# A change to a kernel

A Trainium2 kernel in raw Bass. Each change is traced through the code before it is run; then its result is given, and at the end why.

## The inputs

From the reference program:

~~~python
D_MODEL = 2048
BATCH = 1
SEQ = 256
DEPTH = 2
MIX = D_MODEL
D_MLA = MIX // 2
D_CONV = MIX - D_MLA
N_HEADS = 8
NOPE_DIM = 128
ROPE_DIM = 64
V_DIM = D_MLA // N_HEADS
QK_DIM = NOPE_DIM + ROPE_DIM
Q_LORA = 512
KV_LORA = 256
ROPE_THETA = 10000.0
Q_BLOCK = 128
CONV_K = 31
IN_COLS = Q_LORA + KV_LORA + ROPE_DIM + D_MLA + 2 * D_CONV + D_CONV
EPS = 1e-6
DEPTH_2 = 1
GRID_W = 64
D_MIX = D_MODEL
NH_A = 4
DH_A = D_MIX // 2 // NH_A
W_A = NH_A * DH_A
NH_B = 8
DH_B = (D_MIX - W_A) // NH_B
W_B = NH_B * DH_B
CHUNK = 64
WIN_ROWS_MAX = 8
WIN_COLS = 16
D_FF = ((8 * D_MODEL // 3 + 255) // 256) * 256
CONV_W = 3
N_MOD = 6
N_GATES = 4 * NH_A
IN_SIZES = (W_A, W_A, W_A, W_A, N_GATES, W_B, W_B, W_B)
IN_COLS_2 = sum(IN_SIZES)
IN_SPLITS = tuple(int(s) for s in np.cumsum(IN_SIZES)[:-1])
_drawn_inputs = setup_inputs
def setup_inputs(seed=0):
    out = dict(first_inputs(seed))
    for name, value in second_inputs(seed + 1).items():
        if name != "x":
            out[name + "_2"] = value
    return out
def setup_inputs(seed=0):
    import zlib
    import numpy as np
    out = dict(_drawn_inputs(seed))
    spreads = {}
    factors = {'ada_b': 2.794,
     'q_lat_g': 8.0,
     'kv_lat_g': 3.987,
     'q_norm_g': 8.0,
     'k_norm_g': 8.0,
     'glu_b': 8.0,
     'dw_b': 5.653,
     'conv_ln_g': 3.042,
     'conv_ln_b': 8.0,
     'b_pw': 5.612,
     'g_norm1_2': 8.0,
     'g_head_a_2': 45.2,
     'rpb_2': 8.0,
     'g_norm2_2': 8.0,
     'conv_b_2': 23.698,
     'g_final_2': 8.595}
    for name, (base, spread) in spreads.items():
        noise = np.random.default_rng([zlib.crc32(name.encode()), seed]).standard_normal(out[name].shape)
        drawn = base * np.exp(spread * noise) if base else spread * noise
        out[name] = __import__('jax').numpy.asarray(drawn.astype(out[name].dtype))
    for name, factor in factors.items():
        out[name] = (out[name] * factor).astype(out[name].dtype)
    return out
~~~

## The kernel

This version passes the check below. Parts that the changes do not touch are left out, as marked.

~~~python
from contextlib import ExitStack
import math
import concourse.bass as bass
from concourse import mybir
F32 = mybir.dt.float32
F32R = mybir.dt.float32r
I32 = mybir.dt.int32
ALU = mybir.AluOpType
ACT = mybir.ActivationFunctionType
AX_X = mybir.AxisListType.X
P = 128
T = 256
# ... lines 13 to 16 left out
NH = 8
# ... lines 18 to 23 left out
NHA, DHA = 4, 256
DFF = 5632
FT = DFF // P
GRID = 64
ROWS = T // GRID
WIN_ROWS, WIN_COLS = 8, 16
EPS = 1e-6
# ... lines 31 to 92 left out
def program(nc, a, out):
    ctx = ExitStack()
    base = -(-nc.sbuf_base // 32) * 32
    with ctx:
        def at(name, kb, shape, dt=F32):
            return nc.alloc_sbuf_tensor_at(name, shape, dt, offset=base + int(kb * 1024))
        def sem(name):
            return ctx.enter_context(nc.semaphore(name))
# ... lines 101 to 119 left out
        mod = at("mod", 115.25, [P, 12, KT])
# ... lines 121 to 123 left out
        eps_t = at("eps_t", 118 + 64 / 1024, [P, 1])
# ... lines 125 to 186 left out
        bias = at("bias", B1 + 32, [P, 2, NH, ROWS, GRID])
# ... lines 188 to 192 left out
        va_tok = at("va_tok", B1 + 32, [P, TT, NHA, DHA + 1])
# ... lines 194 to 198 left out
        g_T = at("g_T", B1 + 40 + 32 / 1024, [4 * NHA, T])
        f_row = at("f_row", B1 + 41 + 32 / 1024, [NHA, 2, T])
        l_row = at("l_row", B1 + 43 + 32 / 1024, [NHA, 2, T])
        b_row = at("b_row", B1 + 45 + 32 / 1024, [NHA, 2, T])
        one_row = at("one_row", B1 + 47 + 32 / 1024, [NHA, T])
        g_bias = at("g_bias", B1 + 48 + 64 / 1024, [NHA, 4])
        m_row = at("m_row", B1 + 56.5, [NHA, 2, 2, T])
        i_row = at("i_row", 116, [NHA, 2, T])
        m_spread = at("m_spread", B1 + 48.5, [P, NHA, 2, T])
        a_col = at("a_col", B1 + 60.5, [P, 2, TT, NHA])
        floor_col = at("floor_col", B1 + 60.5 + 64 / 1024, [P, 2, TT, NHA])
        den = at("den", 96 + 128 / 1024, [P, 2, TT])
        hss = at("hss", 96 + 160 / 1024, [P, TT])
        hroot = at("hroot", 96 + 192 / 1024, [P, TT])
        decay = at("decay", 97, [P, 2, TT, T])
        h_tok = at("h_tok", 101, [P, TT, DHA])
        wts = at("wts", 103, [P, 2, TT, T])
        h_part = at("h_part", 107, [P, TT, DHA])
        h_norm = at("h_norm", 109, [P, TT, DHA])
# ... lines 218 to 235 left out
        rows_dram = nc.dram_tensor("rows_dram", [3, NHA, 2, T], F32).ap()
# ... lines 237 to 276 left out
        u_done = sem("u_done")
        conv_tap = sem("conv_tap")
        ln_squared = sem("ln_squared")
        ln_scaled = sem("ln_scaled")
        un_ready = sem("un_ready")
        qk_squared = sem("qk_squared")
        q_squared = sem("q_squared")
        k_rotated = sem("k_rotated")
        k_rope_out = sem("k_rope_out")
        qk_ss = sem("qk_ss")
        qk_std = sem("qk_std")
        qk_ready = sem("qk_ready")
        k_inverse = sem("k_inverse")
        k_scaled = sem("k_scaled")
        scores_ready = sem("scores_ready")
        max_ready = sem("max_ready")
        exp_ready = sem("exp_ready")
        p_ready = sem("p_ready")
        pt_ready = sem("pt_ready")
        pt_out = sem("pt_out")
        o_ready = sem("o_ready")
        o_read = sem("o_read")
        mix_hi_done = sem("mix_hi_done")
        mix_ready = sem("mix_ready")
        dve_step = sem("dve_step")
        act_step = sem("act_step")
        pool_step = sem("pool_step")
        pad_stored = sem("pad_stored")
        bias_loaded = sem("bias_loaded")
        bias_masked = sem("bias_masked")
        rows_ready = sem("rows_ready")
        soft_ready = sem("soft_ready")
        rows_done = sem("rows_done")
        rows_stored = sem("rows_stored")
        rows_spread = sem("rows_spread")
        scores_done = sem("scores_done")
        decay_in = sem("decay_in")
        decay_done = sem("decay_done")
        wts_ready = sem("wts_ready")
        num_read = sem("num_read")
# ... lines 317 to 324 stand in the diff
        glu_out = sem("glu_out")
        G_hi_done = sem("G_hi_done")
        G_ready = sem("G_ready")
        stored = sem("stored")
        gate_bias_loaded = sem("gate_bias_loaded")
        ones_row_done = sem("ones_row_done")
        va_ones = sem("va_ones")
        floor_done = sem("floor_done")
        num_ready = sem("num_ready")
        rope_padded = sem("rope_padded")
        glu_tap = sem("glu_tap")
        gate_stored = sem("gate_stored")
        rows_loaded = sem("rows_loaded")
        x_done = sem("x_done")
        row_squared = sem("row_squared")
        row_root = sem("row_root")
        row_gained = sem("row_gained")
        row_scale = sem("row_scale")
        y_scaled = sem("y_scaled")
        y_last = sem("y_last")
        full = [(k, UK) for k in range(0, KT, UK)]
        prods = []
        def product(*args, **kw):
            g = Product(*args, **kw)
            if prods:
                g.u0 = prods[-1].u0 + prods[-1].blocks * len(prods[-1].units)
                g.b0 = prods[-1].b0 + prods[-1].blocks
                g.unsplit = prods[-1].unsplit + prods[-1].native * prods[-1].blocks * len(prods[-1].units)
            prods.append(g)
            return g
        def plain(start):
            return lambda i, k, B: start + (i * B + k) * CB
        O_ROPE, O_GATE = QLORA + KVLORA, QLORA + KVLORA + ROPE
        O_U, O_CG = O_GATE + DC, O_GATE + 3 * DC
        G = {}
        for l in range(LAYERS):
            wi = a["w_in"][l]
            if l == 0:
                first = G["first"] = product("first", wi, QUARTERS, CB, full, QUARTERS, "a", h_hi, h_lo, plain(0))
            else:
# ... lines 365 to 385 left out
        O_QB = O_G + 4 * NHA
# ... lines 387 to 390 left out
        G["mg"] = product("mg", w2, 1, 4 * NHA, full, 1, "s", h_hi, h_lo, plain(O_G))
# ... lines 392 to 415 left out
        after = {id(g): n for g, n in zip(prods, prods[1:] + [None])}
        PA, PB, PC = 236, 348, 476
# ... lines 418 to 556 left out
        def _(sp):
# ... lines 558 to 581 left out
            def load(g, i, k, before=None, _=None, __=None):
                if g is G["upa"] and before[0] is not g:
                    sp.wait_ge(hA_ready, NHA)
# ... lines 585 to 613 left out
        def _(pool):
            steps = [0]
            def link(ins):
                steps[0] += 1
                ins.then_inc(pool_step, 1)
                pool.wait_ge(pool_step, steps[0])
# ... lines 620 to 623 left out
            pool.memset(eps_t[:], EPS)
            pool.memset(ones[:], 1.0).then_inc(ones_done, 1)
            link(pool.memset(causal[:], 0.0))
# ... lines 627 to 640 left out
            for l in range(LAYERS):
# ... lines 642 to 644 left out
                link(pool.memset(qrT[ROPE:P], 0.0))
# ... lines 646 to 651 left out
            link(pool.memset(lower[:], 0.0))
# ... lines 653 to 657 left out
            link(pool.memset(zrow[:], 0.0))
            pool.dma_start(rpb_pad, zrow[0:nrow, 0:PAD]).then_inc(pad_stored, 16)
            pool.wait_ge(pad_stored, 16)
            mid = GRID - WIN_COLS
            pool.dma_start(rpb_pad[:, mid:mid + 2 * WIN_COLS - 1],
                           a["rpb_2"][0].rearrange("h r c -> (h r) c")).then_inc(pad_stored, 16)
            pool.wait_ge(pad_stored, 32)
            for r in range(ROWS):
                g0 = GRID * (r % 2)
                for h in range(NH):
                    src = bass.AP(rpb_pad.tensor, (h * (2 * WIN_ROWS - 1) + WIN_ROWS - 1 - r) * PAD,
                                  [[1, GRID], [PAD, ROWS], [1, GRID]])
                    pool.dma_start(bias[g0:g0 + GRID, r // 2, h], src).then_inc(bias_loaded, 16)
            pool.wait_ge(bias_loaded, 16 * ROWS * NH)
            every = bias[:].rearrange("p t h r c -> p (t h r) c")
            nv, near, outer = 2 * NH * ROWS, WIN_COLS // 2, GRID - WIN_COLS
            for g0 in range(0, P, GRID):
                left = every[g0:g0 + GRID, :, 0:outer]
                link(pool.affine_select(out=left, in_=left, compare_op=ALU.is_ge, fill=FAR,
                                        base=near - (GRID - 1), pattern=[[0, nv], [1, outer]],
                                        channel_multiplier=1))
                right = every[g0:g0 + GRID, :, WIN_COLS:GRID]
                ins = pool.affine_select(out=right, in_=right, compare_op=ALU.is_ge, fill=FAR,
                                        base=(GRID - 1) + near - 1 - WIN_COLS,
                                        pattern=[[0, nv], [-1, outer]], channel_multiplier=-1)
                ins.then_inc(bias_masked, 1)
            pool.wait_ge(o_read, NH * 3)
            pool.dma_start(g_bias[:], a["b_gates_2"][0].rearrange("(k r) -> r k", r=NHA),
                           allow_slow_non_contiguous=True).then_inc(gate_bias_loaded, 16)
            pool.memset(one_row[:], 1.0).then_inc(ones_row_done, 1)
            pool.memset(va_tok[:, :, :, DHA:DHA + 1], 1.0).then_inc(va_ones, 1)
            pool.wait_ge(rows_done, 1)
            pool.dma_start(rows_dram[0], i_row[:]).then_inc(rows_stored, 16)
            for x in range(2):
                pool.dma_start(rows_dram[1 + x], m_row[:, :, x, :]).then_inc(rows_stored, 16)
            pool.wait_ge(rows_stored, 48)
            pool.dma_start(m_spread[:], rows_dram[1].partition_broadcast(P)).then_inc(rows_spread, 16)
            for d in range(2):
                for x, col in ((0, a_col), (2, floor_col)):
                    for t in range(TT):
                        pool.dma_start(col[:, d, t, :], rows_dram[x, :, d, t * P:(t + 1) * P].rearrange("h p -> p h"),
                                       allow_slow_non_contiguous=True).then_inc(rows_spread, 16)
            pool.wait_ge(gap_summed, 3)
            pool.memset(acc_of(GAP_MOD[3] + 1)[:], 0.0).then_inc(ada_zeroed, 1)
            pool.wait_ge(stat_read, USE["mod11"] + 1)
            pool.dma_start(gate_dram.rearrange("(m p) -> p m", p=P), mod[:, 11, :],
                           allow_slow_non_contiguous=True).then_inc(gate_stored, 16)
            pool.wait_ge(gate_stored, 16)
            wait_out(pool, G["upb"])
            pool.dma_start(gate_row[:], gate_dram.partition_broadcast(P)).then_inc(rows_loaded, 16)
            pool.dma_start(final_row[:], a["g_final_2"].partition_broadcast(P)).then_inc(rows_loaded, 16)
        @block.scalar
        def _(act):
            steps = [0]
            def link(ins):
                steps[0] += 1
                ins.then_inc(act_step, 1)
                act.wait_ge(act_step, steps[0])
            for n, v in enumerate((a["c"], a["c_2"])):
                act.dma_start(c_raw[:, n, :], v[0].rearrange("(k j) -> k j", j=AU).unsqueeze(1).to_broadcast(
                    [DM // AU, CB2, AU])).then_inc(c_loaded, 16)
            act.dma_start(c16_raw[:], a["c"][0].rearrange("(k j) -> k j", j=FROWS)).then_inc(c_loaded, 16)
            act.dma_start(x_tok[:], a["x"][0].rearrange("(t p) n -> p t n", p=P)).then_inc(x_loaded, 16)
            par_dmas = []
            for s, vs in enumerate(par_sources):
                r = 0
                for v in vs:
                    par_dmas.append((v, v.shape[0] // P, s, r))
                    r += v.shape[0] // P
            def par_load(v, n, s, r, done):
                act.dma_start(par_rows[r:r + n, s, :], v.rearrange("(r p) -> r p", p=P)).then_inc(done, 16)
            for x in par_dmas[0:2]:
                par_load(*x, first_loaded)
            act.wait_ge(c_loaded, 48)
            act.activation(c_act[:], c_raw[:], ACT.Silu).then_inc(silu_done, 1)
            act.activation(c16[:], c16_raw[:].unsqueeze(2).to_broadcast([P, FROWS, SUM_COLS]), ACT.Silu).then_inc(c16_done, 1)
            act.dma_start(inv_freq[:], a["inv_freq"].partition_broadcast(P)).then_inc(rope_loaded, 16)
            act.dma_start(pos_i[:], a["positions"][0].rearrange("(t p) -> p t", p=P),
                          allow_slow_non_contiguous=True).then_inc(rope_loaded, 16)
            for x in par_dmas[2:PAR_EARLY]:
                par_load(*x, const_loaded)
            def late_consts(part):
                for x in (par_dmas[PAR_EARLY:PAR_SPLIT], par_dmas[PAR_SPLIT:])[part]:
                    par_load(*x, const_loaded)
                if part == 0:
                    return
                for l in range(LAYERS):
# ... lines 745 to 747 left out
            def tr_copy(n, dst, gain=1.0):
# ... lines 749 to 755 left out
                act.activation(dst, src, ACT.Copy, scale=gain).then_inc(tr_read, 1)
# ... lines 757 to 775 left out
            def halves(g, dst, func, bias_of=None, view=lambda x: x, beside=None):
                def finish(i, k):
                    wait_full(act, g, i, k)
                    for q in range(2):
                        kw = {} if bias_of is None else {"bias": bias_of(i, k, q)}
# ... lines 781 to 789 left out
            def norm_root(r, buf):
                if r == 0:
                    act.wait_ge(tr_read, X_TR + 8)
                    for t in range(KT):
                        act.activation(buf[:, t, :], xT[:, t, :], ACT.Square).then_inc(sq_ready, 1)
# ... lines 795 to 798 left out
                act.activation(dst, src, ACT.Sqrt, scale=1.0 / DM, bias=eps_t[:]).then_inc(stat_read, 1)
            def norm(r, buf, shift):
                if r:
                    norm_root(r, buf)
                if shift is not None:
                    for t in range(KT):
                        act.wait_ge(t_ready, KT * r + t + 1)
                        act.activation(h_hi[:, t, :], buf[:, t, :], ACT.Identity,
                                       bias=mod[:, shift, t:t + 1]).then_inc(h_hi_ready, 1)
            def squares(g, r):
                def of_block(i, k):
                    for q in range(2):
                        wait_read(act, g, i, k, q)
                        act.activation(sq_of[r][:, k % 2, q, :], tile_of(xT, i, k, q, g.body),
                                       ACT.Square).then_inc(sq_ready, 1)
                late = g.body == g.blocks
                def finish(i, k):
                    if k == 0 and isinstance(i, int):
                        act.activation(pos_f[:, 0:1], eps_t[:], ACT.Sqrt)
# ... lines 818 to 820 left out
            def attention(at_, lg, pt):
                def stage(_, s):
                    h = s - 1
                    if 0 <= h < NH:
# ... lines 825 to 827 left out
                        for t in range(TT):
                            ins = act.activation(lg[:, b, t, :], lg[:, b, t, :], ACT.Exp, bias=negmax[:, b, t:t + 1],
                                                 accum_out=sums[:, b, t:t + 1])
# ... lines 831 to 863 left out
            for qt in range(QUARTERS):
                for b in range(4):
                    first_high(qt, b)
                for t in range(KQ * qt, KQ * (qt + 1)):
                    act.wait_ge(t_ready, t + 1)
                    act.activation(h_hi[:, t, :], scr[:, t, :], ACT.Identity, bias=mod[:, 0, t:t + 1]).then_inc(h_hi_ready, 1)
# ... lines 870 to 879 left out
            for l in range(LAYERS):
                p0 = 118 * l
                if l == 0:
                    wait_out(act, first)
                    act.activation(lat_sq[:], lat[:], ACT.Square).then_inc(lat_squared, 1)
                else:
# ... lines 886 to 889 left out
                    act.activation(lat_sq[:], lat[:], ACT.Square).then_inc(lat_squared, 1)
                    narrow(G["krope", l], kropeT)
                def gate_of_u(i, k, g, l=l, p0=p0):
# ... lines 893 to 897 left out
                    for q in range(2):
                        ins = act.activation(sig[:, q, :], half(g, k, q), ACT.Sigmoid,
                                             bias=par[:, bass.ds(pair * 2 + p0 + 78 + q + (4 if g is G["ub", l] else 0), 1)])
                        freed(ins, g, k)
                def latent_root(_, v, l=l):
                    if v == ROOT_STEP:
                        stat_wait(act, f"lat{l}")
                        for s, n in enumerate((QLORA, KVLORA)):
                            ins = act.activation(root[:, s * TT:(s + 1) * TT], stat[:, s * TT:(s + 1) * TT], ACT.Sqrt, scale=1.0 / n,
                                                 bias=eps_t[:])
# ... lines 908 to 914 left out
                def kv_out(i, k, g=g):
                    wait_full(act, g, i, k)
                    for q in range(2):
                        src = half(g, k, q)
                        act.activation(k_sq[:, q * NH + k, 0:NOPE], src[:, 0:NOPE], ACT.Square, accum_out=ss[:, 0, q * NH + k:q * NH + k + 1])
# ... lines 920 to 922 left out
                for t in range(TT):
                    ins = act.activation(k_sq[:, t, NOPE:QK], krope[:, t, :], ACT.Square, accum_out=ss_rope[:, t:t + 1])
                ins.then_inc(qk_squared, 1)
                act.wait_ge(stat_read, USE[f"mean{l}"] + 1)
                act.activation(ln_sq[:], conv[:], ACT.Square).then_inc(ln_squared, 1)
                def qk_root(s):
                    act.activation(ss[:, s, :], ss[:, s, :], ACT.Sqrt, scale=1.0 / QK,
                                   bias=eps_t[:]).then_inc(qk_std, 1)
                def channel_norm(_, n, l=l, p0=p0):
                    if n == VAR_STEP + 1:
                        stat_wait(act, f"var{l}")
                        act.activation(rstd[:, 0, :], stat[:, 0:T], ACT.Sqrt, scale=1.0 / DC,
                                       bias=eps_t[:]).then_inc(stat_read, 1)
                    if n == VAR_STEP + 3:
                        for c in range(CT):
                            if c % 4 == 0:
                                act.wait_ge(ln_scaled, 2 * l + c // 4 + 1)
                            act.activation(conv[:, c, :], conv[:, c, :], ACT.Silu, scale=par[:, p0 + 94 + c:p0 + 95 + c],
                                           bias=par[:, p0 + 102 + c:p0 + 103 + c]).then_inc(un_ready, 1)
# ... lines 942 to 947 left out
                def q_out(i, k, g=g, l=l):
# ... lines 949 to 951 left out
                    for q in range(2):
                        src = half(g, k, q)
                        for j in range(2):
                            n = q * NH + 2 * k + j
                            ins = act.activation(q_sq[:, 2 * q + j, :], src[:, j * QK:(j + 1) * QK], ACT.Square,
                                                 accum_out=ss[:, 1, n:n + 1])
# ... lines 958 to 966 left out
                for t in range(TT):
                    for h in range(NH):
                        ins = act.activation(k_tok[:, t, h, :], k_tok[:, t, h, :], ACT.Copy,
                                             scale=ss[:, 0, t * NH + h:t * NH + h + 1])
# ... lines 971 to 990 left out
            halves(G["qb"], lambda i, k, q: flip(tile_of(qbT, i, k, q, 2))[:, :, ::-1], ACT.Copy, view=flip)
            halves(G["kb"], lambda i, k, q: tile_of(kbT, i, k, q, 2), ACT.Copy)
            halves(G["vb"], lambda i, k, q: vb_tok[:, q, bass.ds(i * (2 * CB) + k * CB, CB)], ACT.Copy)
            attend = attention(2, logit2, probT2)
            halves(G["qa"], lambda i, k, q: tile_of(qaT, i, k, q, 4), ACT.Copy, beside=attend)
            act.wait_ge(o_read, NH * 3)
            narrow(G["mg"], g_T)
            def gate_inputs(_, s):
                if s != ROWS_STEP:
                    return
                act.wait_ge(rows_ready, 1)
                act.wait_ge(gate_bias_loaded, 16)
                for d in range(2):
                    act.activation(i_row[:, d, :], bankT[0:NHA, d * T:(d + 1) * T], ACT.Identity,
                                   bias=g_bias[:, 2 * d:2 * d + 1])
                    ins = act.activation(f_row[:, d, :], bankS[0:NHA, d * T:(d + 1) * T], ACT.Identity,
                                         bias=g_bias[:, 2 * d + 1:2 * d + 2])
                link(ins)
                link(act.activation(l_row[:], f_row[:], ACT.Abs))
                link(act.activation(l_row[:], l_row[:], ACT.Exp, scale=-1.0))
                act.activation(l_row[:], l_row[:], ACT.Ln, bias=1.0).then_inc(soft_ready, 1)
            halves(G["ka"], lambda i, k, q: tile_of(kaT, i, k, q, 4), ACT.Copy, beside=gate_inputs)
            halves(G["va"], lambda i, k, q: va_tok[:, q, bass.ds(i * 2 + k, 1), 0:DHA].rearrange("p a b -> p (a b)"), ACT.Copy)
            act.wait_ge(rows_done, 1)
            def queries_high(_, s):
                if s in QB_STEPS:
                    j = 4 * QB_STEPS.index(s)
                    split_hi(qbT[:, j:j + 4, :], qb_hi[:, j:j + 4, :])
            halves(G["oa"], lambda i, k, q: tile_of(oaT, i, k, q, 4), ACT.Sigmoid, beside=queries_high)
            def head_decay(n, h):
                d = n % 2
                act.wait_ge(decay_in, n + 1)
                for t in range(TT):
                    ins = act.activation(decay[:, d, t, :], decay[:, d, t, :], ACT.Exp, bias=a_col[:, d, t, h:h + 1])
                ins.then_inc(decay_done, 1)
            def head_part(h):
                act.wait_ge(den_done, h + 1)
                for t in range(TT):
                    ins = act.activation(h_part[:, t, :], num_banks[0][t][:, 0:DHA], ACT.Copy,
                                         scale=den[:, 0, t:t + 1])
                ins.then_inc(part_done, 1)
            def head_root(h):
                act.wait_ge(num_read, h + 1)
# ... lines 1034 to 1042 stand in the diff
                    ins = act.activation(h_norm[:, t, :], h_tok[:, t, :], ACT.Copy, scale=hroot[:, t:t + 1])
                ins.then_inc(head_normed, 1)
            def head_high(h):
                act.wait_ge(hA_ready, h + 1)
                split_hi(hA[:, 2 * h:2 * h + 2, :], hA_hi[:, 2 * h:2 * h + 2, :])
            def mlstm(_, s):
                if s == 0:
                    act.wait_ge(rows_spread, ROWS_SPREAD)
                    act.activation(floor_col[:], floor_col[:], ACT.Exp, scale=-1.0).then_inc(floor_done, 1)
                h, step = divmod(s, 3)
                if step == 0:
                    if 1 <= h <= NHA:
                        head_part(h - 1)
                    if h < NHA:
                        head_decay(2 * h, h)
# ... lines 1058 to 1068 stand in the diff
            squares(G["out2a"], 3)
            norm(3, scr2, 9)
            def glu_act(i, k, g, i0):
                for q in range(2):
                    if k == 0:
                        wait_read(act, g, i, 0, q)
                        act.activation(glu[:, q, :], glu[:, q, :], ACT.Gelu,
                                       bias=par[:, bass.ds(i * 2 + 2 * i0 + PB + 40 + q, 1)]).then_inc(glu_out, 1)
                    else:
                        wait_read(act, g, i, 1, q)
                        act.activation(tile_of(G_hi, i, 0, q, 1, 2 * i0), glu[:, q, :], ACT.Copy).then_inc(G_hi_done, 1)
            ahead(act, G["upa"], prep, lambda i, k: glu_act(i, k, G["upa"], 0))
            ahead(act, G["upb"], prep, lambda i, k: glu_act(i, k, G["upb"], UP_FIRST))
            def rows_in(_, v):
                b = v - ROWS_FIRST - 2
                if 0 <= b < 8:
                    tr_copy(Y_TR + b, x_rows[:, b // 4, WB * (b % 4):WB * (b % 4) + WB])
            def row_squares(i, k):
                for t in range(TT):
                    act.wait_ge(x_done, TT * k + t + 1)
                    cols = slice(k * WB, (k + 1) * WB)
                    act.activation(y_rows[:, t, cols], x_rows[:, t, cols], ACT.Square,
                                   accum_out=ss[:, t, k:k + 1]).then_inc(row_squared, 1)
            ahead(act, G["down"], prep, row_squares, rows_in)
            act.wait_ge(row_root, 1)
            act.activation(rsums[:, 0, :], sums[:, 0, :], ACT.Sqrt, scale=1.0 / DM, bias=eps_t[:]).then_inc(row_root, 1)
            act.wait_ge(row_scale, 1)
            for t in range(TT):
                act.activation(y_rows[:, t, 0:DM - WB], y_rows[:, t, 0:DM - WB], ACT.Copy,
                               scale=negmax[:, 0, t:t + 1]).then_inc(y_scaled, 1)
        @block.vector
        def _(dve):
            steps = [0]
            def link(ins):
                steps[0] += 1
                ins.then_inc(dve_step, 1)
                dve.wait_ge(dve_step, steps[0])
            def ada_zero(n):
                dve.memset(acc_of(n)[:], 0.0).then_inc(ada_zeroed, 1)
                dve.wait_ge(ada_zeroed, n - 1)
            def ada_add(n, j, m, fixed, rounds):
# ... lines 1110 to 1112 left out
                dve.scalar_tensor_tensor(out=acc, in0=(ada_late if n == 11 else ada_raw)[:, slot, :],
                                         scalar=c_act[:, 0 if n < 6 else 1, bass.ds(m, 1)],
                                         in1=acc, op0=ALU.mult, op1=ALU.add).then_inc(ada_used, 1)
            def mod_out(n):
                stat_wait(dve, f"mod{n}")
                b = groups[n][2]
                ins = dve.tensor_tensor(by_half(mod[:, n, :]), summed_halves(stat), by_half(par[:, b:b + KT]), ALU.add)
# ... lines 1120 to 1122 left out
            def first_piece(qt, j):
# ... lines 1124 to 1128 left out
                else:
                    dve.wait_ge(ada_used, first_count[0])
                    ins = dve.scalar_tensor_tensor(out=acc, in0=first_slot(slot)[:, 0, :], scalar=c16[:, j, 0:1],
                                                   in1=acc, op0=ALU.mult, op1=ALU.add)
# ... lines 1133 to 1141 left out
            def first_tiles(qt, between):
# ... lines 1143 to 1154 left out
                dve.tensor_tensor(mod[:, 0:2, cols], sums_, bias_, ALU.add).then_inc(done, 1)
                dve.wait_ge(done, count)
                link(dve.scalar_tensor_tensor(out=gainA[:, cols], in0=mod[:, 1, cols], scalar=1.0,
                                              in1=par[:, 3 * KT + KQ * qt:3 * KT + KQ * (qt + 1)], op0=ALU.add, op1=ALU.mult))
                between()
                for t in range(KQ * qt, KQ * (qt + 1) + 2):
# ... lines 1161 to 1163 left out
                    if t >= KQ * qt + 2:
                        c = t - 2
                        dve.wait_ge(h_hi_ready, c + 1)
                        dve.scalar_tensor_tensor(out=h_lo[:, c, :], in0=scr[:, c, :], scalar=mod[:, 0, c:c + 1],
                                                 in1=h_hi[:, c, :].bitcast(F32), op0=ALU.add,
# ... lines 1169 to 1199 left out
            def norm_root(r):
                dve.wait_ge(stat_read, USE[f"norm{r}"] + 1)
                if r:
                    dve.reciprocal(root[:, 0:TT], root[:, 0:TT]).then_inc(root_done, 1)
                else:
                    link(dve.reciprocal(rstd[:, 0, :], rstd[:, 0, :]))
            def norm(r, buf, gain, scale, shift):
                if r:
                    norm_root(r)
                if r in GAP_MOD:
                    dve.wait_ge(gap_summed, r)
                    b = groups[GAP_MOD[r]][2]
                    link(dve.tensor_tensor(by_half(mod[:, GAP_MOD[r], :]), summed_halves(bankO), by_half(par[:, b:b + KT]), ALU.add))
                if scale is not None:
                    link(dve.scalar_tensor_tensor(out=gainA[:], in0=mod[:, scale, :], scalar=1.0,
                                                  in1=par[:, gain:gain + KT], op0=ALU.add, op1=ALU.mult))
# ... lines 1216 to 1222 left out
                for t in range(KT + 2):
# ... lines 1224 to 1226 left out
                    if t >= 2 and shift is not None:
                        c = t - 2
                        dve.wait_ge(h_hi_ready, KT * r + c + 1)
                        dve.scalar_tensor_tensor(out=h_lo[:, c, :], in0=buf[:, c, :], scalar=mod[:, shift, c:c + 1],
                                                 in1=h_hi[:, c, :].bitcast(F32), op0=ALU.add,
                                                 op1=ALU.subtract).then_inc(h_ready, 1)
            def attention(at_, lg, scale_of, mask_of, finish):
                def stage(_, s):
                    h = s
                    if h < NH:
# ... lines 1237 to 1240 left out
                        for ts, scale in scale_of(h):
                            ins = dve.scalar_tensor_tensor(out=lg[:, b, ts, :], in0=scores[:, ts, :], scalar=scale,
                                                           in1=mask_of(h)[:, ts, :], op0=ALU.mult, op1=ALU.add)
                        link(ins)
                        link(dve.reduce_max(negmax[:, b, :], lg[:, b], AX_X))
                        dve.tensor_scalar(negmax[:, b, :], negmax[:, b, :], -1.0, None, ALU.mult).then_inc(max_ready, 1)
                    h = s - 2
                    if 0 <= h < NH:
# ... lines 1249 to 1251 left out
                        link(dve.reciprocal(rsums[:, b, :], sums[:, b, :]))
# ... lines 1253 to 1265 left out
            def add_squares(g, r, i, k):
# ... lines 1267 to 1269 left out
                dve.tensor_tensor(total, total, sq_of[r][:, (k + 1) % 2], ALU.add).then_inc(sq_summed, 1)
            def is_last(g, i, k):
                return isinstance(i, int) and i == g.blocks // g.body - 1 and k == g.body - 1
            def residual(g, n, first=0, r=None):
                if r is not None:
                    dve.memset(sq_of[r][:, 1:3], 0.0).then_inc(sq_summed, 1)
                def finish(i, k):
# ... lines 1277 to 1279 left out
                    for q in range(2):
                        x = tile_of(xT, i, k, q, g.body, first)
                        ins = dve.scalar_tensor_tensor(out=x, in0=half(g, k, q), scalar=col_of(mod[:, n, :], i, k, q, g.body, first),
                                                       in1=x, op0=ALU.mult, op1=ALU.add)
# ... lines 1284 to 1296 left out
            def rope_angles():
                dve.wait_ge(rope_loaded, 32)
                link(dve.tensor_copy(pos_f[:], pos_i[:]))
                for t in range(TT):
                    ins = dve.tensor_scalar(wrap[:, 0, t, :], inv_freq[:], pos_f[:, t:t + 1], None, ALU.mult)
                link(ins)
                turns, ang = wrap[:, 1], wrap[:, 0]
                link(dve.tensor_scalar(turns, ang, 0.5 / math.pi, ROUND, ALU.mult, ALU.add))
                link(dve.tensor_scalar(turns, turns, ROUND, None, ALU.subtract))
                for part in TWO_PI:
                    link(dve.scalar_tensor_tensor(out=ang, in0=turns, scalar=-part, in1=ang, op0=ALU.mult, op1=ALU.add))
                link(dve.tensor_scalar(ang, ang, PI_IN, -PI_IN, ALU.min, ALU.max))
                link(dve.tensor_scalar(cosT[:], ang, 0.5 * math.pi, None, ALU.add))
                link(dve.tensor_scalar(turns, cosT[:], PI_IN, -2.0 * math.pi, ALU.is_gt, ALU.mult))
                link(dve.tensor_tensor(turns, turns, cosT[:], ALU.add))
# ... lines 1312 to 1329 left out
            for l in range(LAYERS):
# ... lines 1331 to 1338 left out
                def value_of_u(i, k, g, l=l, p0=p0):
# ... lines 1340 to 1345 left out
                    for q in range(2):
                        dst = u_pad[:, bass.ds(pair * 2 + q + first, 1), TAPS - 1:UW].rearrange("p a b -> p (a b)")
                        ins = dve.scalar_tensor_tensor(out=dst, in0=half(g, k, q),
                                                       scalar=par[:, bass.ds(pair * 2 + p0 + 70 + q + first, 1)],
                                                       in1=sig[:, q, :], op0=ALU.add, op1=ALU.mult)
                        freed(ins, g, k)
                def latent_inverse(_, v, l=l):
                    if v == ROOT_STEP + 1:
                        dve.wait_ge(stat_read, USE[f"lat{l}"] + 1)
                        dve.reciprocal(root[:], root[:]).then_inc(root_done, 1)
# ... lines 1356 to 1363 left out
                def convolve(steps, l=l, p0=p0):
                    for n in steps:
                        pair, k = divmod(n, TAPS)
                        for c in range(2):
# ... lines 1368 to 1371 left out
                            if k == 0:
                                ins = dve.tensor_scalar(acc, src, w, par[:, p0 + 86 + ch:p0 + 87 + ch], ALU.mult, ALU.add)
                            else:
                                dve.wait_ge(conv_tap, CT * TAPS * l + 2 * (n - 1) + c + 1)
                                ins = dve.scalar_tensor_tensor(out=conv[:, ch, :] if k == TAPS - 1 else acc, in0=src,
                                                               scalar=w, in1=acc, op0=ALU.mult, op1=ALU.add)
# ... lines 1378 to 1389 left out
                dve.scalar_tensor_tensor(out=conv[:], in0=mean, scalar=-1.0 / DC, in1=conv[:], op0=ALU.mult,
                                         op1=ALU.add).then_inc(stat_read, 1)
                def rope_tables(l=l):
# ... lines 1393 to 1397 left out
                    link(ins)
                def rotate(x1, x2, tabs, tmp):
                    for j, u in enumerate((x1, x2, x2, x1)):
                        ins = dve.tensor_tensor(tmp[j], u, tabs[j], ALU.mult)
                    link(ins)
                    dve.tensor_tensor(x1, tmp[0], tmp[1], ALU.subtract)
                    return dve.tensor_tensor(x2, tmp[2], tmp[3], ALU.add)
                def k_rotate(l=l):
# ... lines 1406 to 1408 left out
                    dve.tensor_tensor(ss[:, 0, :].rearrange("p (t h) -> p t h", t=TT),
                                      ss[:, 0, :].rearrange("p (t h) -> p t h", t=TT),
                                      ss_rope[:].unsqueeze(2).to_broadcast([P, TT, NH]), ALU.add).then_inc(qk_ss, 1)
                def k_scale(l=l):
                    dve.wait_ge(qk_std, 2 * l + 1)
                    dve.reciprocal(ss[:, 0, :], ss[:, 0, :]).then_inc(k_inverse, 1)
# ... lines 1415 to 1420 left out
                def q_root(l=l):
                    dve.wait_ge(qk_std, 2 * l + 2)
                    link(dve.reciprocal(ss[:, 1, :], ss[:, 1, :]))
                    link(dve.tensor_scalar(ss[:, 1, :], ss[:, 1, :], QK ** -0.5, None, ALU.mult))
                def channel_norm(_, n, l=l):
                    if n == VAR_STEP + 2:
                        dve.wait_ge(stat_read, USE[f"var{l}"] + 1)
                        link(dve.reciprocal(rstd[:, 0, :], rstd[:, 0, :]))
# ... lines 1429 to 1436 left out
                def pw_out(i, k, g=g, p0=p0):
                    wait_full(dve, g, i, k)
                    for q in range(2):
                        c = 2 * k + q
                        freed(dve.scalar_tensor_tensor(out=cgate[:, c, :], in0=half(g, k, q),
                                                       scalar=par[:, p0 + 110 + c:p0 + 111 + c], in1=cgate[:, c, :],
                                                       op0=ALU.add, op1=ALU.mult), g, k)
# ... lines 1444 to 1471 left out
            attend = attention(2, logit2, lambda h: [(slice(0, TT), P ** -0.5)], lambda h: bias[:, :, h].rearrange("p t r c -> p t (r c)"),
# ... lines 1473 to 1480 left out
            def gate_rows():
                dve.wait_ge(soft_ready, 1)
                dve.wait_ge(ones_row_done, 1)
                link(dve.scalar_tensor_tensor(out=f_row[:], in0=f_row[:], scalar=0.0, in1=l_row[:],
                                              op0=ALU.min, op1=ALU.subtract))
                for d in range(2):
                    ins = dve.tensor_tensor_scan(way[d](b_row[:, d, :]), one_row[:], way[d](f_row[:, d, :]), 0.0,
                                                 ALU.mult, ALU.add)
                link(ins)
                link(dve.tensor_tensor(i_row[:], i_row[:], b_row[:], ALU.subtract))
                for d in range(2):
                    ins = dve.tensor_tensor_scan(way[d](m_row[:, d, 0, :]), one_row[:], way[d](i_row[:, d, :]), -3e38,
                                                 ALU.mult, ALU.max)
                link(ins)
                link(dve.tensor_tensor(m_row[:, :, 1, :], m_row[:, :, 0, :], b_row[:], ALU.add))
                dve.tensor_scalar(m_row[:, :, 0, :], m_row[:, :, 0, :], -1.0, None, ALU.mult).then_inc(rows_done, 1)
            def head_decay(n):
                h, d = divmod(n, 2)
                if n == 0:
                    dve.wait_ge(rows_spread, ROWS_SPREAD)
                dve.tensor_tensor(decay[:, d], m_spread[:, h, d, :].unsqueeze(1).to_broadcast([P, TT, T]),
                                  (lower, causal)[d][:], ALU.add).then_inc(decay_in, 1)
            def head_weights(n):
                d = n % 2
                dve.wait_ge(decay_done, n + 1)
                dve.wait_ge(scores_done, 2 * TT * (n // 2 + 1))
                dve.scalar_tensor_tensor(out=wts[:, d], in0=pairT(bankS[:]), scalar=DHA ** -0.5, in1=decay[:, d],
                                         op0=ALU.mult, op1=ALU.mult).then_inc(wts_ready, 1)
            def head_den(h):
                dve.wait_ge(num_ready, h + 1)
                if h == 0:
                    dve.wait_ge(floor_done, 1)
                sums_ = quad[:, :, DHA].rearrange("p (d t) -> p d t", d=2)
                link(dve.scalar_tensor_tensor(out=den[:], in0=sums_, scalar=-1.0, in1=floor_col[:, :, :, h],
                                              op0=ALU.mult, op1=ALU.max))
                dve.tensor_tensor(den[:], den[:], sums_, ALU.max).then_inc(den_in, 1)
                dve.wait_ge(den_in, h + 1)
                dve.reciprocal(den[:], den[:]).then_inc(den_done, 1)
            def head_sum(h):
                dve.wait_ge(part_done, h + 1)
                for t in range(TT):
                    ins = dve.scalar_tensor_tensor(out=h_tok[:, t, :], in0=num_banks[1][t][:, 0:DHA],
# ... lines 1523 to 1531 stand in the diff
                    c = 2 * h + j
                    ins = dve.scalar_tensor_tensor(out=hA[:, c, :], in0=turn_bank[:, j * T:(j + 1) * T],
                                                   scalar=par[:, PB + c:PB + c + 1], in1=oaT[:, c, :],
                                                   op0=ALU.mult, op1=ALU.mult)
                ins.then_inc(hA_ready, 1)
            def mlstm(_, s):
                h, step = divmod(s, 3)
                if step == 0:
                    if 1 <= h <= NHA:
                        head_den(h - 1)
                    if h < NHA:
                        head_decay(2 * h)
                        head_decay(2 * h + 1)
                    if h >= 2:
                        head_gate(h - 2)
                    if 1 <= h <= NHA:
                        head_sum(h - 1)
                    if h < NHA:
                        head_weights(2 * h)
                        head_weights(2 * h + 1)
# ... lines 1552 to 1559 stand in the diff
                split_lo(hA[:, 2 * h:2 * h + 2, :], hA_hi[:, 2 * h:2 * h + 2, :], hA_lo[:, 2 * h:2 * h + 2, :])
            through(G["mg"])
            through(G["ka"], none, lambda _, s: gate_rows() if s == ROWS_STEP + 1 else None)
            through(G["va"])
            def queries_low(_, s):
                if s - 1 in QB_STEPS:
                    j = 4 * QB_STEPS.index(s - 1)
                    split_lo(qbT[:, j:j + 4, :], qb_hi[:, j:j + 4, :], qb_lo[:, j:j + 4, :])
            through(G["oa"], none, queries_low)
            mod_out(9)
            dve.wait_ge(mask_done, 2)
            through(G["out2b"], residual(G["out2b"], 8), mlstm)
            through(G["out2a"], residual(G["out2a"], 8, r=3), squares_before_last(G["out2a"], 3))
            norm(3, scr2, PB + 8, 10, 9)
            def glu_dve(i, k, g, i0):
                wait_full(dve, g, i, k)
                for q in range(2):
                    if k == 0:
                        src, acc = half(g, k, q), glu[:, q, :]
                        w = [par[:, bass.ds(i * 2 + 2 * i0 + first + q, 1)] for first in (PB + 84, PC, PC + FT)]
                        dve.tensor_scalar(acc, src, w[1], None, ALU.mult).then_inc(glu_tap, 1)
                        dve.wait_ge(glu_tap, i * 4 + (4 * i0 + 2 * q + 1))
                        dve.scalar_tensor_tensor(out=acc[:, 1:T], in0=src[:, 0:T - 1], scalar=w[0], in1=acc[:, 1:T],
                                                 op0=ALU.mult, op1=ALU.add).then_inc(glu_tap, 1)
                        dve.wait_ge(glu_tap, i * 4 + (4 * i0 + 2 * q + 2))
                        ins = dve.scalar_tensor_tensor(out=acc[:, 0:T - 1], in0=src[:, 1:T], scalar=w[2],
                                                       in1=acc[:, 0:T - 1], op0=ALU.mult, op1=ALU.add)
                        freed(ins, g, k)
                    else:
                        dve.wait_ge(glu_out, i * 2 + (2 * i0 + q + 1))
                        ins = dve.tensor_tensor(glu[:, q, :], glu[:, q, :], half(g, k, q), ALU.mult)
                        freed(ins, g, k)
                if k == 1:
                    for q in range(2):
                        dve.wait_ge(G_hi_done, i * 2 + (2 * i0 + q + 1))
                        dve.tensor_tensor(tile_of(G_lo, i, 0, q, 1, 2 * i0), glu[:, q, :],
                                          tile_of(G_hi, i, 0, q, 1, 2 * i0).bitcast(F32), ALU.subtract).then_inc(G_ready, 1)
                    dve.wait_ge(G_ready, i * 2 + (2 * i0 + 2))
            through(G["upa"], lambda i, k: glu_dve(i, k, G["upa"], 0))
            mod_out(11)
# ... lines 1600 to 1605 left out
            def row_residual(i, k, g=G["down"]):
# ... lines 1607 to 1613 left out
                for t in range(TT):
                    freed(dve.tensor_tensor(gated[:], half(g, k, t), gate_row[:, cols], ALU.mult), g, k)
                    wait_read(dve, g, i, k, t)
                    dve.tensor_tensor(x_rows[:, t, cols], x_rows[:, t, cols], gated[:], ALU.add).then_inc(x_done, 1)
# ... lines 1618 to 1624 left out
            dve.reciprocal(negmax[:, 0, :], rsums[:, 0, :]).then_inc(row_scale, 1)
# ... lines 1626 to 1631 left out
        def _(pe):
# ... lines 1633 to 1945 left out
            def gate_inputs(_, s):
# ... lines 1947 to 1950 left out
                for kind, dst in enumerate((bankT, bankS)):
                    for d in range(2):
                        c = 2 * NHA * d + NHA * kind
                        last = pe.matmul(dst[0:NHA, d * T:(d + 1) * T], ident[0:4 * NHA, c:c + NHA], g_T[:],
# ... lines 1955 to 1960 left out
            def mlstm(_, s):
                h, step = divmod(s, 3)
                if step == 0 and h < NHA:
# ... lines 1964 to 1969 left out
                if step == 2 and h < NHA:
# ... lines 1971 to 1975 left out
                    for d in range(2):
                        pe.wait_ge(wts_ready, 2 * h + d + 1)
                        for t in range(TT):
                            for r in range(TT):
                                last = pe.matmul(num_banks[d][t][:, 0:DHA + 1], wts[:, d, r, t * P:(t + 1) * P],
                                                 va_tok[:, r, h, :], start=(r == 0), stop=(r == TT - 1))
                    last.then_inc(num_ready, 1)
                if step == 2 and 1 <= h <= NHA:
# ... lines 1984 to 2024 left out
~~~

## The check

Each version is built for the chip and then run in the instruction-level simulator with its race detector on. The run must end, and the outputs must be finite and agree with the reference within bounds. A version can fail by a data race, a semaphore race, a deadlock, NaN or inf, wrong values, a read of memory that it has not written, or a refusal by the build. The simulator fills memory that was never written with NaN and refuses most reads of bytes that still belong to an earlier tile.

## Change 1, to the kernel above

~~~diff
--- before.py
+++ after.py
@@ -317,8 +317,6 @@
         den_in = sem("den_in")
         den_done = sem("den_done")
         part_done = sem("part_done")
-        head_rooted = sem("head_rooted")
-        head_scale = sem("head_scale")
         head_normed = sem("head_normed")
         head_turned = sem("head_turned")
         hA_ready = sem("hA_ready")
@@ -1034,9 +1032,9 @@
                 for t in range(TT):
                     ins = act.activation(h_part[:, t, :], h_tok[:, t, :], ACT.Square, accum_out=hss[:, t:t + 1])
                 link(ins)
-                act.activation(hss[:], hss[:], ACT.Sqrt, scale=1.0 / DHA, bias=eps_t[:]).then_inc(head_rooted, 1)
+                link(act.activation(hss[:], hss[:], ACT.Ln, scale=1.0 / DHA, bias=eps_t[:]))
+                link(act.activation(hroot[:], hss[:], ACT.Exp, scale=-0.5))
             def head_norm(h):
-                act.wait_ge(head_scale, h + 1)
                 if h:
                     act.wait_ge(head_turned, h)
                 for t in range(TT):
@@ -1058,11 +1056,10 @@
                         head_decay(2 * h + 1, h)
                     if 1 <= h <= NHA:
                         head_root(h - 1)
+                        head_norm(h - 1)
                     if h == NHA + 1:
                         head_high(NHA - 1)
                 if step == 1:
-                    if 1 <= h <= NHA:
-                        head_norm(h - 1)
                     if 2 <= h <= NHA:
                         head_high(h - 2)
             ahead(act, G["out2b"], prep, none, mlstm)
@@ -1523,9 +1520,6 @@
                                                    scalar=den[:, 1, t:t + 1], in1=h_part[:, t, :],
                                                    op0=ALU.mult, op1=ALU.add)
                 ins.then_inc(num_read, 1)
-            def head_scaled(h):
-                dve.wait_ge(head_rooted, h + 1)
-                dve.reciprocal(hroot[:], hss[:]).then_inc(head_scale, 1)
             def head_gate(h):
                 dve.wait_ge(head_turned, h + 1)
                 for j in range(2):
@@ -1552,8 +1546,6 @@
                     if h == NHA + 1:
                         head_low(NHA - 1)
                 if step == 1:
-                    if 1 <= h <= NHA:
-                        head_scaled(h - 1)
                     if 2 <= h <= NHA:
                         head_low(h - 2)
             def head_low(h):
~~~

### Trace

1. Hunks in order.
 - Declarations: semaphores `head_rooted` and `head_scale` are removed.
 - Scalar `head_root`: the `Sqrt` in place on `hss` becomes a linked `Ln` in place on `hss`, then a linked `Exp` with scale -0.5 into `hroot`. Both use `act_step`.
 - Scalar `head_norm`: the wait on `head_scale` is removed.
 - Scalar `mlstm`: `head_norm(h - 1)` moves from step 1 to step 0, after `head_root(h - 1)`.
 - Vector: `head_scaled` (wait `head_rooted`, reciprocal into `hroot`, increment `head_scale`) is removed, along with its call at step 1.

2. Are any users of the removed names left? The printed waits and increments were in `head_root`, `head_norm` and `head_scaled`, and all of them go. Both `if step == 1:` blocks keep a body (`head_high`, `head_low`), so no block is empty.

3. Does the arithmetic match? Before: 1/sqrt(ss/256 + eps). Now: Ln gives L = ln(ss/256 + eps), and Exp gives e^(-L/2), the same quantity. With `eps_t` = 1e-6 and a nonnegative sum, the Ln argument is at least 1e-6, so L is no lower than about -13.8 and the Exp result is at most 1000. No infinity arises for a finite sum. The Trainium skill on ScalarE activation tables gives exp a 400 ULP budget, about 5e-5 relative, and sqrt a looser one. The new error is a small scale per row, although the check's exact bounds are not printed.

4. Are the new operands legal? `hss` and `hroot` are SBUF [P, 2] fp32, at 96 KiB + 160 and + 192 bytes. Each holds 8 bytes, and `den` at + 128 holds 16, ending at + 144. There is no overlap and no growth. `bias=eps_t[:]` is [P, 1], written by the pool memset and used by the former Sqrt as well. `Ln` and `Exp` already occur with an immediate bias and with no bias. Alternating table sets costs time only, because the build places the loads.

5. Read-after-write on the scalar queue: in-order issue alone would not protect a pointer scalar. The squares write `hss` for t = 0 and 1, and `link(ins)` waits for the second one. Ln is linked, so Exp reads finished `hss`. Exp is linked, so `scale=hroot[:, t:t + 1]` in `head_norm` reads finished `hroot`. `link` increments the counter and `act_step` once each, so two more uses keep the absolute counts equal. `head_root` already held a `link`, at the same place in the stage.

6. Is overwriting `hroot` for the next head safe? The reads by `head_norm(0)` end in `head_normed`. The body of the vector `head_gate(0)` opens with `dve.wait_ge(head_turned, h + 1)`, and the vector queue reaches `head_sum(1)` only after it. `head_root(1)` waits `num_read` 2. The lines in PE that connect `head_normed` to `head_turned` are left out, but the reads and the new writes also share the strict FIFO scalar queue, with several linked instructions between. The old reader of `hss` on the vector engine is gone.

7. Can the earlier `head_norm` deadlock? Slot 1, step 0: scalar runs part(0), decays 2 and 3, then root(0), which waits `num_read` 1. Vector runs den(0), decay inputs 2 and 3, then sum(0), so the wait is met. norm(0) has no turned wait.
 Slot 2: root(1) waits `num_read` 2. Vector gives it after `head_gate(0)`, which needs `head_turned` 1. `head_norm(1)` then waits `head_turned` 1, already reached.
 Slot 4: root(3) needs `num_read` 4, after `head_gate(2)` with `head_turned` 3. norm(3) waits exactly 3. The moved wait is implied by the preceding one in every slot, so it adds no cycle.

8. Do the moved accesses race? `h_norm` for head 1 is written after `head_turned` 1, the same guard as before. `h_tok` is read by norm(h) after `num_read` h + 1. The next `head_sum` follows `head_gate`, whose wait on `head_turned` stands behind that norm. `h_part`, overwritten by the squares, was read by `head_sum`, and `num_read` covers that. The next `head_part` is later on scalar and behind links.

9. Does an early `head_normed` mislead PE? It still counts one per head, and norm(h) cannot pass `head_turned` h, so no extra count runs ahead. PE's turn is in its step 2 block (body left out), later than either placement. `head_high(h - 2)` at step 1 waits `hA_ready` h - 1, produced by `head_gate(h - 2)` in step 0, which does not depend on the removed `head_scaled`.

10. Weighing: no fault was found. The riskiest new access is the pointer-scalar read of `hroot` straight after its writer on the same engine, closed by `link(act.activation(hroot[:], ...))`. What remains is numeric tolerance of Ln followed by Exp, which is expected to be small. The forecast is a pass.

Verdict before the run: it passes the check (chance of passing: 91 in 100).

### Result

The version passed the check.

## Why change 1 passed

A near version was refused by the build:

~~~text
AssertionError: tensor_scalar on nc.gpsimd: op0=add and op1=pow must each be one of bypass, add, subtract, mult, max, min, is_equal, is_gt, is_ge, is_le, is_lt, the Pool engine's TENSOR_SCALAR op set (neuron-cc: NCC_IXCG966 "Instruction engine check failed (Pool)"; a bit-vector op pair is a Vector-engine-only form there, NCC_IBIR766). not_equal and the bit-vector ops run on nc.vector.tensor_scalar; divide, pow, mod and abs_max on neither engine's tensor_scalar
  line 2019, in kernel: program(nc, a, out)
  line 613, in program: @block.gpsimd
  line 704, in _: pool.tensor_scalar(hroot[:], hss[:], EPS, -0.5, ALU.add, ALU.pow).then_inc(head_scale, 1)
~~~

From that version to this one:

~~~diff
--- before.py
+++ after.py
@@ -318,6 +318,4 @@
         den_done = sem("den_done")
         part_done = sem("part_done")
-        head_squared = sem("head_squared")
-        head_scale = sem("head_scale")
         head_normed = sem("head_normed")
         head_turned = sem("head_turned")
@@ -700,7 +698,4 @@
             pool.wait_ge(gap_summed, 3)
             pool.memset(acc_of(GAP_MOD[3] + 1)[:], 0.0).then_inc(ada_zeroed, 1)
-            for h in range(NHA):
-                pool.wait_ge(head_squared, h + 1)
-                pool.tensor_scalar(hroot[:], hss[:], EPS, -0.5, ALU.add, ALU.pow).then_inc(head_scale, 1)
             pool.wait_ge(stat_read, USE["mod11"] + 1)
             pool.dma_start(gate_dram.rearrange("(m p) -> p m", p=P), mod[:, 11, :],
@@ -1036,9 +1031,9 @@
                 act.wait_ge(num_read, h + 1)
                 for t in range(TT):
-                    ins = act.activation(h_part[:, t, :], h_tok[:, t, :], ACT.Square, scale=DHA ** -0.5,
-                                         accum_out=hss[:, t:t + 1])
-                ins.then_inc(head_squared, 1)
+                    ins = act.activation(h_part[:, t, :], h_tok[:, t, :], ACT.Square, accum_out=hss[:, t:t + 1])
+                link(ins)
+                link(act.activation(hss[:], hss[:], ACT.Ln, scale=1.0 / DHA, bias=eps_t[:]))
+                link(act.activation(hroot[:], hss[:], ACT.Exp, scale=-0.5))
             def head_norm(h):
-                act.wait_ge(head_scale, h + 1)
                 if h:
                     act.wait_ge(head_turned, h)
~~~

The easiest place to break is the chain inside `head_root`. Ln reads the accumulator output `hss`, Exp reads Ln's result, and `head_norm` reads `hroot` as `scale=hroot[:, t:t + 1]`, all on ScalarE. The Trainium skill's VectorE page reports a ScalarE accumulator output used as the next op's `scale` operand read stale when no semaphore stands between. Here `link(ins)` and the two `link(act.activation(...))` calls each wait on `act_step`, so the removed waits on `head_scale` are not missed.

The near version took the inverse root on Pool with `pool.tensor_scalar(hroot[:], hss[:], EPS, -0.5, ALU.add, ALU.pow)`. The deciding rule comes from the message: Pool's TENSOR_SCALAR op set has no pow, and neither engine's tensor_scalar takes it. This version deletes that loop and forms the same power as `ACT.Ln` with `scale=1.0 / DHA, bias=eps_t[:]`, then `ACT.Exp` with `scale=-0.5`. Both functions already run on ScalarE in this kernel. The mean over 256 columns, formerly `scale=DHA ** -0.5` inside Square, moves into the Ln scale. The build refused the near version, so its waits and values were not run.

The trace in hindsight. The forecast was right. Step 5 decides it, with steps 3 and 4 on value and legality and step 7 on order. Recounted: `den` fills 16 bytes from + 128 to + 144; the Ln floor is -13.8 and the Exp ceiling 1000; 400 ULP is about 4.8e-5; in slot 4, `num_read` 4 follows `head_gate(2)` on `head_turned` 3, the value `head_norm(3)` needs. Steps 6, 8 and 9 lean on PE's left-out path from `head_normed` to `head_turned`; step 9's "later than either placement" is read from the step 2 guard only. The pass settles the open tolerance doubt and the build's acceptance of Ln and Exp in the simulator. Table loads on a chip were not run.

To carry over. When a power is moved between engines, check the op against that engine's allowed set. When a cross-engine handshake is dropped for a same-engine chain, check that each producer, accumulator output included, is waited on before its reader.
